# A change to a kernel

A Trainium2 kernel in raw Bass. Each change is traced through the code before it is run; then its result is given, and at the end why.

## The inputs

From the reference program:

~~~python
D_MODEL = 1024
BATCH = 1
SEQ = 1024
DEPTH = 1
CONV_CH = D_MODEL // 2
CONV_WIDTH = 31
DA_HEADS = 4
DA_HEAD_DIM = 64
DA_V_DIM = 2 * DA_HEAD_DIM
ATTN_W = DA_HEADS * DA_V_DIM
N_BRANCH = 2
COL_CONV = 2 * CONV_CH
COL_Q = DA_HEADS * 2 * DA_HEAD_DIM
COL_K = DA_HEADS * 2 * DA_HEAD_DIM
COL_V = ATTN_W
COL_GATE = N_BRANCH * D_MODEL
IN_COLS = COL_CONV + COL_Q + COL_K + COL_V + COL_GATE
N_GROUPS = 4
EXPERTS_PER_GROUP = 8
N_EXPERTS = N_GROUPS * EXPERTS_PER_GROUP
TOP_K_IN_GROUP = 2
D_EXPERT = D_MODEL // 2
Q_BLOCK = 128
ROW_BLOCK = 128
EPS = 1e-6
HEAD_DIM = 64
RWKV_HEADS = 4
RWKV_N = 64
RWKV_W = RWKV_HEADS * RWKV_N
RWKV_DECAY_RANK = 64
RWKV_AAA_RANK = 64
RWKV_GATE_RANK = 128
RWKV_LN_EPS = 64e-5
MLSTM_HEADS = 4
MLSTM_DV = 64
MLSTM_DK = 32
MLSTM_W = MLSTM_HEADS * MLSTM_DV
MLSTM_CONV = 4
MLSTM_CHUNK = 64
GATE_SOFTCAP = 15.0
SWA_Q_HEADS = 4
SWA_KV_HEADS = 2
SWA_WINDOW = 128
SWA_W = SWA_Q_HEADS * HEAD_DIM
SWA_KV_W = SWA_KV_HEADS * HEAD_DIM
FOX_HEADS = 4
def setup_inputs(seed=0):
    out = dict(first_inputs(seed))
    for name, value in second_inputs(seed + 1).items():
        if name != "x":
            out[name + "_2"] = value
    return out
def setup_inputs(seed=0):
    import zlib
    import numpy as np
    out = dict(_drawn_inputs(seed))
    spreads = {}
    factors = {'lambda_q1': 3.038,
     'b_router_group': 3.118,
     'b_router_expert': 3.335,
     'rwkv_w_up_2': 4.029,
     'rwkv_ln_b_2': 6.377,
     'mlstm_conv_b_2': 4.361,
     'mlstm_b_i_2': 8.0,
     'swa_sinks_2': 42.885,
     'ffn_conv_b_2': 5.223}
    for name, (base, spread) in spreads.items():
        noise = np.random.default_rng([zlib.crc32(name.encode()), seed]).standard_normal(out[name].shape)
        drawn = base * np.exp(spread * noise) if base else spread * noise
        out[name] = jnp.asarray(drawn.astype(out[name].dtype))
    for name, factor in factors.items():
        out[name] = (out[name] * factor).astype(out[name].dtype)
    return out
~~~

## The kernel

This version passes the check below. Parts that the changes do not touch are left out, as marked.

~~~python
import math
from contextlib import ExitStack
import numpy as np
import concourse.bass as bass
from concourse import mybir
F32 = mybir.dt.float32
F32R = mybir.dt.float32r
I32 = mybir.dt.int32
U32 = mybir.dt.uint32
ACT = mybir.ActivationFunctionType
ALU = mybir.AluOpType
AX = mybir.AxisListType.X
P = 128
S = 1024
D = 1024
NT = S // P
KT = D // P
HALF = 512
# ... lines 19 to 27 left out
FT = DE // P
ROWS = 2 * S + EXPERTS * P
BLOCKS = ROWS // P
COL_QKV, COL_GATE = 1024, 2560
RW = 256
CHUNK = 32
ML0, SW0, FX0, N_IN = 1024, 1800, 2312, 3084
WINDOW = 128
DFF = 2816
# ... lines 37 to 70 left out
        off = 0
# ... lines 72 to 97 left out
        self.ps = ctx.enter_context(nc.psum_tensor("banks", [P, 8, HALF], F32))
# ... lines 99 to 108 left out
        self.ident_r, self.causal_r, self.causal_t_r = (self.sb(self.ctx, f"{name}_r", [P, P], F32R) for name in ("ident", "causal", "causal_t"))
    def sem(self, name):
        self.sems.append(self.nc.alloc_semaphore(name))
        return self.sems[-1]
# ... lines 113 to 116 left out
    def sb(self, scope, name, shape, dt=F32, side=None):
        return scope.enter_context(self.nc.sbuf_tensor(name, shape, dt, side=side))
    def dram(self, name, shape, dt=F32):
        return self.nc.dram_tensor(name, shape, dt).ap()
    def const(self, name):
        table, a, b = CONST_PLACES[name]
        return self.tables[table][:, a:b]
    def vec(self, name, j=0, n=1):
        tile, row, _ = self.vplaces[name]
# ... lines 126 to 133 left out
    turned, lam_landed, lam_dot, lam_exp = K.sem("rows_turned"), K.sem("lam_landed"), K.sem("lam_dot"), K.sem("lam_exp")
    loads = 0
    with ExitStack() as scope, nc.Block() as block:
        rows = K.sb(scope, "vector_rows", [P, tiles, P])
# ... lines 138 to 141 left out
        sources = []
# ... lines 143 to 154 left out
        def _(sp):
            sp.dma_start(K.tables["shape_consts"][:], A["shape_consts"]).then_inc(const_landed, 16)
            for j, name in enumerate(("lambda_q1", "lambda_q2", "lambda_k1", "lambda_k2")):
                sp.dma_start(lam4[:, j, :], A[name].to_broadcast([P, HD])).then_inc(lam_landed, 16)
            sp.wait_ge(zeroed, 1)
            for dst, src in sources:
                sp.dma_start(dst, src).then_inc(landed, 16)
        @block.tensor
        def _(pe):
            pe.wait_ge(const_landed, 16)
            pe.wait_ge(landed, 16 * len(sources))
            for t in range(tiles):
                mm = nc.tensor.transpose(K.ps[:, 0, t * P:(t + 1) * P], rows[:, t, :], K.const("ident"))
            mm.then_inc(turned, 1)
# ... lines 169 to 195 left out
def norm_and_turn(K, tag, x, gain, hi, lo, room, landed=None, keep=None):
    nc = K.nc
    squared, meaned, rooted, rated, begun = (K.sem(f"{tag}_{n}") for n in ("squared", "meaned", "rooted", "rated", "begun"))
    scaled, turned, gained, rounded = (K.sem(f"{tag}_{n}") for n in ("scaled", "turned", "gained", "rounded"))
# ... lines 200 to 204 left out
        whole = room.rearrange("p (b k n) -> p b k n", b=2, k=KT)
# ... lines 206 to 208 left out
            def _(sp):
                sp.dma_start(keep.rearrange("(t p) d -> p t d", p=P), x[:]).then_inc(x_kept, 16)
                sp.wait_ge(x_kept, 16)
# ... lines 212 to 274 left out
def project_columns(K, tag, weight, h_hi, h_lo, units, slabs, gates=None, vector=None, stores=None, beside=None):
    nc = K.nc
    stores = stores or {}
    U, C = len(units), KT * len(slabs)
# ... lines 279 to 398 left out
        def _(pool):
            for n, m in enumerate(sizes):
                pool.wait_ge(rounded, n + 1)
                nc.gpsimd.tensor_tensor(w_lo[:, n % 2, 0:m], w[:, n % 2, 0:m], w_hi[:, n % 2, 0:m].bitcast(F32), ALU.subtract) \
                    .then_inc(split, 1)
# ... lines 404 to 424 left out
    def tokens(tile, lead=0):
        return lambda h: tile[:, lead + h * HALF:lead + (h + 1) * HALF]
# ... lines 427 to 447 left out
    summed, centred, squared, varied, rooted, ready = (K.sem(f"cn_{n}") for n in
        ("summed", "centred", "squared", "varied", "rooted", "ready"))
# ... lines 450 to 492 left out
def group_norm_and_turn(K, tag, src, groups, gain, dst, gate=None):
# ... lines 494 to 496 left out
    squared, summed, meaned, rooted, scaled, turned, kept = (K.sem(f"{tag}_{n}") for n in
        ("squared", "summed", "meaned", "rooted", "scaled", "turned", "kept"))
# ... lines 499 to 504 left out
        def _(act):
            with act.Fori(0, NT // 2) as i:
                for b in range(2):
                    act.wait_ge(summed, i * 2 + (b + 1))
                    nc.scalar.activation(sq[:, b, :], src[:, i * 2 + b, :], ACT.Square).then_inc(squared, 1)
            act.wait_ge(meaned, 1)
            nc.scalar.activation(rstd[:], ss[:], ACT.Sqrt).then_inc(rooted, 1)
# ... lines 512 to 560 left out
def part_rows(K, tag, jobs, slots=None):
# ... lines 562 to 568 left out
        def _(act):
            for n, (src, _, _) in enumerate(jobs):
                if n >= count:
                    act.wait_ge(stored[n % count], 32 * (n // count))
                nc.scalar.activation(hi[0:src.shape[0], n % count, :], src, ACT.Copy).then_inc(rounded, 1)
        @block.vector
        def _(dve):
            for n, (src, _, _) in enumerate(jobs):
                m = src.shape[0]
                dve.wait_ge(rounded, n + 1)
                nc.vector.tensor_tensor(lo[0:m, n % count, :], src, hi[0:m, n % count, :].bitcast(F32), ALU.subtract).then_inc(split, 1)
        @block.sync
        def _(sp):
            for n, (src, to_hi, to_lo) in enumerate(jobs):
                sp.wait_ge(split, n + 1)
                sp.dma_start(to_hi, hi[0:src.shape[0], n % count, :].bitcast(F32)).then_inc(stored[n % count], 16)
                sp.dma_start(to_lo, lo[0:src.shape[0], n % count, :].bitcast(F32)).then_inc(stored[n % count], 16)
            for b in range(count):
                sp.wait_ge(stored[b], 32 * len(range(b, len(jobs), count)))
CHUNKS = [(half, j, max(half * HALF, j * P), (half + 1) * HALF - max(half * HALF, j * P))
          for half in range(2) for j in range(4 * (half + 1))]
def soft_attention(K, tag, q_tiles, k_tiles, values, v_col, dv, o, o_col, paired, exps_room, turned_room, decay=None):
# ... lines 591 to 601 left out
    hi_made, lo_made, filled, scored, peaked, exped, combined, turned, kept, weighed, finished = (K.sem(f"{tag}_{n}") for n in
        ("hi_made", "lo_made", "filled", "scored", "peaked", "exped", "combined", "turned", "kept", "weighed", "finished"))
# ... lines 604 to 625 left out
            def _(pool):
                pool.wait_ge(filled, 1)
                for i in range(pairs):
                    for x in range(2):
                        if i:
                            pool.wait_ge(scored, 2 * (NT * i - 1) + x + 1)
                        pool.dma_start(k2[(1 - x) * HD:(1 - x) * HD + 2, x, :], decay[2 * i + x]).then_inc(decay_landed, 16)
# ... lines 633 to 758 left out
            def finish(u):
                i, t = units[u]
                dve.wait_ge(weighed, u + 1)
                place = o[:, t, o_col + i * outs * dv:o_col + (i + 1) * outs * dv]
                nc.vector.tensor_tensor(place.rearrange("p (x n) -> p x n", x=outs), out_bank(u).rearrange("p (x n) -> p x n", x=outs),
                                        share[:, 0:outs, t].unsqueeze(2).to_broadcast([P, outs, dv]), ALU.mult).then_inc(finished, 1)
# ... lines 765 to 889 left out
    meaned, rooted, scaled, turned, kept, routed, biased = (K.sem(f"r_{n}") for n in
        ("meaned", "rooted", "scaled", "turned", "kept", "routed", "biased"))
# ... lines 892 to 979 left out
        self.K = K
# ... lines 981 to 984 left out
    def load(self, sp, name, e, slots, free=None, split=None):
# ... lines 986 to 1001 left out
        def _(dve):
            nc.vector.memset(nothing[:], 0.0).then_inc(zeroed, 1)
        @block.sync
        def _(sp):
            sp.wait_ge(zeroed, 1)
            width = nothing.shape[1]
            sp.dma_start(results[sure * P:ROWS].rearrange("(p b) (c d) -> p (b c) d", p=P, d=width),
                         nothing[:].unsqueeze(1).to_broadcast([P, (BLOCKS - sure) * D // width, width])).then_inc(cleared, 16)
# ... lines 1010 to 1012 left out
    exped, peaked, chosen, counted, placed, zeroed, cleared, scattered = (K.sem(f"c_{n}") for n in
        ("exped", "peaked", "chosen", "counted", "placed", "zeroed", "cleared", "scattered"))
    with ExitStack() as scope, nc.Block() as block:
        sb = lambda name, shape, dt=F32: K.sb(scope, f"c_{name}", shape, dt)
# ... lines 1017 to 1028 left out
        tokens, zeros = sb("tokens", [P, NT], I32), sb("zeros", [P, BLOCKS], I32)
# ... lines 1030 to 1116 left out
        def _(sp):
            sp.wait_ge(owned, 1)
            first, second = (experts.expert(sp, expert_of_block, n) for n in range(2))
            experts.load(sp, "w_gate_e", first, range(4))
            experts.load(sp, "w_up_e", first, range(4, 8))
            experts.load(sp, "w_gate_e", second, range(8, 12))
        @block.scalar
        def _(act):
            act.wait_ge(peaked, 1)
            nc.scalar.activation(gexp[:], gexp[:], ACT.Exp).then_inc(exped, 1)
            act.wait_ge(peaked, 2)
            nc.scalar.activation(gap[:], gap[:], ACT.Exp).then_inc(exped, 1)
# ... lines 1129 to 1131 left out
            nc.tensor.matmul(K.ps[:, 0, 0:NT * EXPERTS], K.const("before"), both[:].rearrange("p t e -> p (t e)"),
                             start=True, stop=False, skip_group_check=True)
# ... lines 1134 to 1155 left out
    turned, x_rounded, x_kept, w_rounded, w_split, consumed = (K.sem(f"e_{n}") for n in
        ("turned", "x_rounded", "x_kept", "w_rounded", "w_split", "consumed"))
    silued, gated, mid_turned, mid_rounded, mid_kept, y_kept = (K.sem(f"e_{n}") for n in
        ("silued", "gated", "mid_turned", "mid_rounded", "mid_kept", "y_kept"))
# ... lines 1160 to 1224 left out
                    last = nc.tensor.transpose(x_banks[:, k, :], xb[:, b, k * P:(k + 1) * P], K.const("ident"))
# ... lines 1226 to 1244 left out
                    last = nc.tensor.transpose(mid_bank[:, k * P:(k + 1) * P], mid[:, k * P:(k + 1) * P], K.const("ident"))
# ... lines 1246 to 1268 left out
                last = nc.tensor.transpose(x_banks[:, k, :], xb[:, 0, k * P:(k + 1) * P], K.const("ident"))
# ... lines 1270 to 1372 left out
            def step(i, b):
                n = i * 2 + b
                for j in range(12):
                    if j == 3:
                        gate_up(n + 1, stream(i, b, 0)[0])
                    if j == 5:
                        split_mid(n + 1)
                    if j == 11:
                        split_x(n + 2, b)
                    split_w(*stream(i, b, j))
# ... lines 1383 to 1410 left out
        def _(act):
            square_rows(K, "a", act, x, junk, added, 0)
        @block.gpsimd
        def _(pool):
            for t in range(NT):
                for c in range(2):
                    pool.indirect_dma_start(y[:, t, c, :], None, results,
                                            bass.IndirectOffsetOnAxis(ap=dest[:, 2 * t + c:2 * t + c + 1], axis=0)) \
                        .then_inc(gathered[t // 2], 16)
# ... lines 1420 to 1432 left out
    turned, kept, staged = K.sem(f"{tag}_turned"), K.sem(f"{tag}_kept"), K.sem(f"{tag}_staged")
# ... lines 1434 to 1436 left out
        def _(dve):
            with dve.Fori(0, NT // 2) as i:
                for b in range(2):
                    dve.wait_ge(turned, i * 2 + (b + 1))
                    nc.vector.tensor_copy(stage[:, b, :], src[:, i * 2 + b, :]).then_inc(staged, 1)
# ... lines 1442 to 1462 left out
    begun = K.sem(f"{tag}_squaring")
# ... lines 1464 to 1468 left out
def project_and_add(K, tag, srcT, depth, weight, gain_row, x, y, src, out, squares=False):
# ... lines 1470 to 1697 left out
def prepare_mixers(K, Z, R):
    nc, A = K.nc, K.A
    CAP, DK = 15.0, 32
    filtered, silued, saved = (K.sem(f"q_{n}") for n in ("filtered", "silued", "saved"))
    const_landed = K.sem("q_const_landed")
    landed, biased, capped, decayed, logged, summed, turned, rows_saved, spread, revealed, spread_kept = (K.sem(f"q_{n}") for n in
        ("landed", "biased", "capped", "decayed", "logged", "summed", "turned", "rows_saved", "spread", "revealed", "spread_kept"))
    with ExitStack() as scope, nc.Block() as block:
        sb = lambda name, shape: K.sb(scope, f"q_{name}", shape)
# ... lines 1707 to 1740 left out
                mm = nc.tensor.transpose(K.ps[:, 1, 4 * i:4 * i + 4], keys[:, 0, i * P:(i + 1) * P], K.const("ident")[0:4, 0:4])
# ... lines 1742 to 1788 left out
def window_attention(K, tag, q_rows, k_rows, v, v_col, o, o_col):
    nc = K.nc
    dk, DV, N = HD, 64, 2 * NT
    loaded = [K.sem(f"{tag}_loaded{x}") for x in range(2)]
    scored, peaked, exped, rated, turned, turned_kept, weighed, stored = (K.sem(f"{tag}_{n}") for n in
        ("scored", "peaked", "exped", "rated", "turned", "turned_kept", "weighed", "stored"))
    begun, rows_filled = K.sem(f"{tag}_begun"), K.sem(f"{tag}_rows_filled")
    with ExitStack() as scope, nc.Block() as block:
# ... lines 1797 to 1814 left out
        def _(sp):
            with sp.Fori(0, 2) as i:
                for x in range(2):
                    row = sp.snap((i * 2 + x) * dk)
                    sp.wait_ge(weighed, i * N + (NT * x + 1))
                    sp.dma_start(qh[0:dk, x, :], q_rows[bass.ds(row, dk), :]).then_inc(loaded[x], 16)
                    sp.dma_start(kh[0:dk, x, :], k_rows[bass.ds(row, dk), :]).then_inc(loaded[x], 16)
# ... lines 1822 to 1840 left out
                        mm = nc.tensor.transpose(turn_bank(n)[:, j * P:(j + 1) * P], p[:, s, j * P:(j + 1) * P], K.const("ident"))
# ... lines 1842 to 1885 left out
        def _(act):
# ... lines 1887 to 1890 left out
            with act.Fori(0, 2) as i:
# ... lines 1892 to 1904 left out
                def finish(n):
                    x, t, _, _, s = place(n)
                    act.wait_ge(rated, i * N + (n + 1))
                    act.wait_ge(weighed, i * N + (n + NT + 2))
                    act.sem_inc(begun, 1)
                    nc.scalar.activation(o[:, t, bass.ds(i * (2 * DV) + (x * DV + o_col), DV)], out_bank(n), ACT.Copy,
                                         scale=share[:, s:s + 1]).then_inc(stored, 1)
# ... lines 1912 to 1919 left out
def mlstm_attention(K, tag, R, values, v_col, o, o_col):
    nc = K.nc
    HM, DK, DV = 4, 32, 64
# ... lines 1923 to 1925 left out
    filled, staged, scored, exped, mixed, weighed, rated, stored, fetching, begun = (K.sem(f"{tag}_{n}") for n in
# ... lines 1927 to 1941 left out
    with ExitStack() as scope, nc.Block() as block:
# ... lines 1943 to 1952 left out
        def _(pool):
            pool.wait_ge(filled, 1)
            with pool.Fori(0, HM // 2) as i:
                for x in range(2):
# ... lines 1957 to 1959 left out
                    for n, (q_part, k_part) in enumerate((("hi", "hi"), ("lo", "hi"), ("hi", "lo"), ("lo", "lo"))):
                        rows = slice(n * DK, (n + 1) * DK)
# ... lines 1962 to 1995 left out
            def step(i, x, more):
                scores(i, x, 1)
                weigh(i, x, 0)
                if more:
                    scores(*following(i, x), 0)
                weigh(i, x, 1)
# ... lines 2002 to 2004 left out
        def _(act):
# ... lines 2006 to 2012 left out
            def finish(i, x, half):
                for t in range(4 * half, 4 * half + 4):
                    act.wait_ge(rated, i * 16 + (8 * x + t + 1))
                    act.sem_inc(begun, 1)
                    nc.scalar.activation(o[:, t, bass.ds((i * 2 + x) * DV + o_col, DV)], K.ps[:, 6 + t % 2, 0:DV], ACT.Copy,
                                         scale=share[:, t % 2:t % 2 + 1]).then_inc(stored, 1)
            def step(i, x, more):
                exps(i, x, 1)
                finish(i, x, 0)
                if more:
                    exps(*following(i, x), 0)
                finish(i, x, 1)
# ... lines 2025 to 2049 left out
            def step(i, x, more):
                mix(i, x, 1)
                rate(i, x, 0)
                if more:
                    mix(*following(i, x), 0)
                rate(i, x, 1)
            mix(0, 0, 0)
            each_head(dve, step)
def mixer_columns(Z, D):
# ... lines 2059 to 2066 left out
    def leaving(name, col, count, scale=1.0, func=ACT.Copy):
# ... lines 2068 to 2080 left out
    for t in range(NT):
        tokens = slice(t * P, (t + 1) * P)
# ... lines 2083 to 2085 left out
class RwkvGates:
    ORDER = (6, 7, 2, 3, 0, 1, 4, 5)
    def __init__(self, K, scope, z, zm, W, scratch):
        self.K, self.z, self.zm, self.W, self.scratch = K, z, zm, W, scratch
# ... lines 2090 to 2092 left out
        self.scored, self.cut, self.m_saved, self.m_loaded, self.solved, self.t_saved = (K.sem(f"rm_{n}") for n in
            ("scored", "cut", "m_saved", "m_loaded", "solved", "t_saved"))
        self.up, self.g_up = K.sb(scope, "rg_up", [P, RW]), K.sb(scope, "rg_g_up", [P, RW])
        self.rows = K.sb(scope, "rm_rows", [P, CHUNK, CHUNK])
# ... lines 2097 to 2102 left out
    def on_tensor(self, pe, u):
        K, nc, zm = self.K, self.K.nc, self.zm
# ... lines 2105 to 2113 left out
        if u == 3:
            pe.wait_ge(self.loaded, 48)
            pe.wait_ge(self.squashed, 2)
            low_rank(slice(0, 64)).then_inc(self.projected, 1)
        if u == 5:
            pe.wait_ge(self.gated, 2)
            low_rank(slice(64, P)).then_inc(self.projected, 1)
        if u == 7:
            pe.wait_ge(self.squares, 1)
            pe.wait_ge(self.gated, 4)
            pair_sums().then_inc(self.summed, 1)
        if u == 12:
            pe.wait_ge(self.squares, 2)
            pe.wait_ge(self.rooted, 1)
            pair_sums().then_inc(self.summed, 1)
        if u == 15:
            pe.wait_ge(self.spent, 1)
            each_bank(lambda j: self.g_up[:, j * P:(j + 1) * P], lambda j, tokens: zm[:, 7, tokens]).then_inc(self.projected, 1)
        if u in (17, 18):
            for t in range(4 * (u - 17), 4 * (u - 17) + 4):
# ... lines 2134 to 2137 left out
                for h in range(4):
                    rows = slice(64 * (h % 2), 64 * (h % 2) + 64)
                    tokens = slice(t * P, (t + 1) * P)
                    bank = 4 + 2 * (t % 2) + h % 2
                    mm = nc.tensor.matmul(K.ps[:, bank, (h // 2) * P:(h // 2 + 1) * P], self.W["kk"][rows, h // 2, tokens],
                                          self.W["b"][rows, h // 2, tokens], start=True, stop=True)
                mm.then_inc(self.scored, 1)
    def leave_banks(self, pe):
        pe.wait_ge(self.cut, NT)
    def on_scalar(self, act, n):
        K, nc, zm, A = self.K, self.K.nc, self.zm, self.K.A
# ... lines 2149 to 2155 left out
        if n == 2:
            act.wait_ge(self.mixed, 2)
            nc.scalar.activation(zm[0:64, 6, :], zm[0:64, 6, :], ACT.Tanh).then_inc(self.squashed, 1)
            nc.scalar.activation(zm[:, 7, :], zm[:, 7, :], ACT.Sigmoid).then_inc(self.squashed, 1)
# ... lines 2160 to 2166 left out
        if n == 8:
            act.wait_ge(self.summed, 1)
# ... lines 2169 to 2172 left out
        if n == 13:
            act.wait_ge(self.summed, 2)
            nc.scalar.activation(self.tmp, self.c, ACT.Exp, scale=-1.0).then_inc(self.exped, 1)
            act.drain()
            nc.scalar.activation(self.c, self.c, ACT.Exp).then_inc(self.exped, 1)
        if n == 16:
            act.wait_ge(self.projected, 3)
            act.wait_ge(self.spent, 1)
            for j in range(2):
                nc.scalar.activation(self.W["g"][:, j, :], self.banks()[:, j, :], ACT.Copy).then_inc(self.gated, 1)
        if n == 21:
            act.wait_ge(self.cut, NT)
            for q in range(4):
                for half in range(2):
                    tokens = slice(q * CHUNK, (q + 1) * CHUNK)
                    act.dma_start(self.scratch["minus"].rearrange("(c u) t s -> c t u s", c=4)[q, :, 16 * half:16 * half + 16, :],
                                  self.c[tokens, half, HALF:].rearrange("t (u s) -> t u s", s=CHUNK)).then_inc(self.m_saved, 16)
        if n == 22:
            act.wait_ge(self.m_saved, 16 * 8)
            act.dma_start(self.rows[:], self.scratch["minus"]).then_inc(self.m_loaded, 16)
        if n == 34:
            act.wait_ge(self.solved, 1)
            act.dma_start(self.scratch["inverse"], self.inverse()).then_inc(self.t_saved, 16)
        if n == 35:
            act.wait_ge(self.t_saved, 16)
    def inverse(self):
        return self.c[:, 1, :].rearrange("p (u t) -> p u t", t=CHUNK)
    def on_vector(self, dve, kept):
        K, nc, z, zm, W = self.K, self.K.nc, self.z, self.zm, self.W
        ts, tt, stt = nc.vector.tensor_scalar, nc.vector.tensor_tensor, nc.vector.scalar_tensor_tensor
        tmp, a, c, lw = self.tmp, self.a, self.c, self.lw
        r, k, v, kk, within = zm[:, 0:2, :], zm[:, 2:4, :], zm[:, 4:6, :], W["kk"], zm[:, 6, :]
        def mix(place):
# ... lines 2206 to 2210 left out
            for j in range(tile, tile + 2):
                stt(zm[:, j, :], zm[:, j, :], K.vec("rwkv_mu_2", j), z[:, j, 1:S + 1], ALU.mult, ALU.add).then_inc(self.mixed, 1)
# ... lines 2213 to 2219 left out
        tt(tmp, kk[:], kk[:], ALU.mult).then_inc(self.squares, 1)
# ... lines 2221 to 2246 left out
        tt(a, kk[:], a, ALU.mult)
        dve.wait_ge(self.exped, 3)
        dve.drain()
        tt(a, a, tmp, ALU.mult)
        tt(kk[:], kk[:], lw, ALU.mult)
        tt(k, k, tmp, ALU.mult)
        tt(r, r, c, ALU.mult)
# ... lines 2254 to 2262 stand in the diff
            masked = c[:, t % 2, 0:HALF].rearrange("p (h n) -> p h n", h=4)
            dve.wait_ge(self.scored, t + 1)
            for e in range(2):
                scores = K.ps[:, 4 + 2 * (t % 2) + e, 0:2 * P].rearrange("p (j n) -> p j n", j=2)
                stt(masked[:, e::2, :], scores, -1.0, below, ALU.mult, ALU.mult)
            dve.drain()
            nc.vector.tensor_reduce(self.minus(t), masked.rearrange("p h (c s) -> p h s c", s=CHUNK), AX, ALU.add).then_inc(self.cut, 1)
    def on_vector_last(self, dve):
        nc, rows, inv = self.K.nc, self.rows, self.inverse()
        prod = self.c[:, 0, :].rearrange("p (u t) -> p u t", t=CHUNK)
# ... lines 2273 to 2275 left out
        nc.vector.memset(self.c[:, 1, 0::CHUNK + 1], 1.0)
        for t in range(1, CHUNK):
            dve.drain()
            nc.vector.tensor_tensor(prod[:, 0:t, 0:t], rows[:, t, 0:t].unsqueeze(1).to_broadcast([P, t, t]),
                                    inv[:, 0:t, 0:t], ALU.mult)
            dve.drain()
            nc.vector.tensor_reduce(inv[:, 0:t, t], prod[:, 0:t, 0:t], AX, ALU.add)
        dve.drain()
        dve.sem_inc(self.solved, 1)
# ... lines 2285 to 2487 stand in the diff
    summed, centred, squared, meaned, rooted = (K.sem(f"rf_{n}") for n in ("summed", "centred", "squared", "meaned", "rooted"))
    with ExitStack() as scope, nc.Block() as block:
        sq = K.sb(scope, "rf_sq", [P, 2, S])
        var = K.sb(scope, "rf_var", [P, 2, S])
        def banks(n):
            return K.ps[:, n:n + 4, :].rearrange("p (j h) n -> p j (h n)", j=2)
        @block.tensor
        def _(pe):
            for n, src in enumerate((y, sq)):
                if n:
                    pe.wait_ge(squared, 1)
                for j in range(2):
                    for h in range(2):
                        mm = nc.tensor.matmul(K.ps[:, 4 * n + 2 * j + h, :], K.const("pair"), src[:, j, h * HALF:(h + 1) * HALF],
                                              start=True, stop=True)
                mm.then_inc(summed, 1)
        @block.vector
        def _(dve):
            stt = nc.vector.scalar_tensor_tensor
            dve.wait_ge(summed, 1)
            stt(y[:], banks(0), -1.0 / 64, y[:], ALU.mult, ALU.add).then_inc(centred, 1)
            dve.wait_ge(summed, 2)
# ... lines 2510 to 2522 left out
        def _(act):
            act.wait_ge(centred, 1)
            nc.scalar.activation(sq[:], y[:], ACT.Square).then_inc(squared, 1)
            act.wait_ge(meaned, 1)
            nc.scalar.activation(var[:], var[:], ACT.Sqrt).then_inc(rooted, 1)
def first_block(K, x, x_landed):
    x_dram = K.A["x"].rearrange("o s d -> (o s) d")
    rows, results = K.dram("expert_rows", (S, D)), K.dram("expert_results", (ROWS, D))
    table = K.dram("expert_table", (ROWS, 1), I32)
    flat = x[:].rearrange("p t d -> p (t d)")
    with ExitStack() as right, ExitStack() as scope:
        h_hi, h_lo = (K.sb(right, f"h1_{part}", [P, KT, S], F32R, side="right") for part in ("hi", "lo"))
        conv = K.sb(scope, "conv", [P, CT, S])
        nothing, cleared = K.sb(scope, "nothing", [P, 256]), K.sem("e_cleared")
        with ExitStack() as inner:
            whole = K.sb(inner, "n1_whole", [P, 2 * D])
# ... lines 2539 to 2569 left out
def mixers(K, h_hi, h_lo, h_scope, y_scope):
    nc = K.nc
    both = ("hi", "lo")
    R = {name: K.dram(name, (RW, S)) for name in ("fox_q", "fox_k", "swa_q", "swa_k", "mlstm_o")}
    R["values"], R["band"] = K.dram("mixer_values", (S, 3 * RW)), K.dram("window_band", (4, 3 * P))
    mlstm = {f"{r}_{part}": K.dram(f"mlstm_{r}_{part}", (P, S)) for r in "qk" for part in both}
    decay, mlstm["rise"] = K.dram("fox_decay", (4, 2, S)), K.dram("mlstm_rise", (4, 2, S))
    scratch = {n: K.dram(f"rwkv_{n}", (P, CHUNK, CHUNK)) for n in ("minus", "inverse")}
    targets = {name: [[(R[name][j * P:(j + 1) * P], slice(0, P))] for j in range(2)] for name in ("fox_q", "fox_k", "swa_q", "mlstm_o")}
    targets["swa_k"] = [[(R["swa_k"][(2 * g + r) * HD:(2 * g + r + 1) * HD], slice(g * HD, (g + 1) * HD)) for g in range(2) for r in range(2)]]
    targets["values"] = R["values"]
    with ExitStack() as scope:
        sb = lambda name, shape: K.sb(scope, name, shape)
        Z = {"mlstm": sb("z_mlstm", [P, 2, 3 + S]), "gates": sb("z_gates", [4, 3, S])}
        K.tables["rwkv_consts"] = sb("rwkv_table", [P, K.A["rwkv_consts"].shape[1]])
# ... lines 2585 to 2591 stand in the diff
                def _(dve):
                    nc.vector.memset(z[:, :, 0:1], 0.0)
                    nc.vector.memset(Z["mlstm"][:, :, 0:3], 0.0)
                @block.sync
                def _(sp):
                    sp.dma_start(K.tables["rwkv_consts"][:], K.A["rwkv_consts"]).then_inc(table_landed, 16)
                    sp.wait_ge(table_landed, 16)
            units, slabs, stores = mixer_columns(Z, targets)
            with ExitStack() as shadow:
                beside = RwkvGates(K, shadow, z, zm, W, scratch)
# ... lines 2602 to 2604 left out
            yT = K.sb(y_scope, "yT", [P, KT, S], side="right")
            rwkv_chunks(K, zm, W, scratch, zm[:, 6:8, :])
# ... lines 2607 to 2637 left out
def build(nc, A, out):
    with ExitStack() as ctx:
        K = Kernel(nc, A, out, ctx)
        K.place_vectors()
        x_kept, x_mixed = K.dram("x_kept", (S, D)), K.dram("x_mixed", (S, D))
        h_scope, y_scope = ctx.enter_context(ExitStack()), ctx.enter_context(ExitStack())
        with ExitStack() as scope:
# ... lines 2645 to 2649 left out
            whole = K.sb(scope, "n3_whole", [P, 2 * D])
# ... lines 2651 to 2670 left out
def kernel(**inputs):
# ... lines 2672 to 2677 left out
    for name, a in given.items():
        arrays[f"in_{name}_dram"] = a
        A[name] = nc.dram_tensor(f"in_{name}_dram", a.shape, mybir.dt.from_np(a.dtype), kind="ExternalInput").ap()
# ... lines 2681 to 2684 left out
~~~

## The check

Each version is built for the chip and then run in the instruction-level simulator with its race detector on. The run must end, and the outputs must be finite and agree with the reference within bounds. A version can fail by a data race, a semaphore race, a deadlock, NaN or inf, wrong values, a read of memory that it has not written, or a refusal by the build. The simulator fills memory that was never written with NaN and refuses most reads of bytes that still belong to an earlier tile.

## Change 1, to the kernel above

~~~diff
--- before.py
+++ after.py
@@ -2254,9 +2254,7 @@
         dve.drain()
         dve.wait_ge(self.summed, 2)
         tt(W["bonus"], self.banks(), v, ALU.mult).then_inc(self.spent, 1)
-        for half in range(2):
-            nc.vector.tensor_copy(W["whole"][:].rearrange("p (j e) n -> p e j n", e=2)[:, half],
-                                  c[64 * half:64 * half + 64, :, CHUNK - 1::CHUNK])
+        nc.vector.tensor_copy(W["whole"][:], c[:, :, CHUNK - 1::CHUNK])
         dve.drain()
         below = K.const("chunk_below").unsqueeze(1).to_broadcast([P, 2, P])
         for t in range(NT):
@@ -2285,203 +2283,209 @@
 def rwkv_chunks(K, zm, W, scratch, y):
     nc = K.nc
     H, N = 4, 64
-    (staged, shifted, turned, tokens_kept, scored, masked, crossed, x_kept, solved, uw_kept, moved, queried, h_kept, g_kept, q_kept,
-     stepped, s_kept, y_ready, y_kept, begun, summed, own_kept, cleared, solve_loaded) = (K.sem(f"rs_{n}") for n in
-        ("staged", "shifted", "turned", "tokens_kept", "scored", "masked", "crossed", "x_kept", "solved", "uw_kept", "moved", "queried",
-         "h_kept", "g_kept", "q_kept", "stepped", "s_kept", "y_ready", "y_kept", "begun", "summed", "own_kept", "cleared", "solve_loaded"))
+    (turned, tokens_kept, scored, masked, crossed, x_kept, solved, uw_kept, queried, q_kept, moved, low_kept, high_kept, summed,
+     own_kept, stepped, s_kept, spread, y_ready, y_kept, cleared, solve_loaded) = (K.sem(f"rs_{n}") for n in
+        ("turned", "tokens_kept", "scored", "masked", "crossed", "x_kept", "solved", "uw_kept", "queried", "q_kept", "moved", "low_kept",
+         "high_kept", "summed", "own_kept", "stepped", "s_kept", "spread", "y_ready", "y_kept", "cleared", "solve_loaded"))
     with ExitStack() as scope, nc.Block() as block:
         sb = lambda name, shape: K.sb(scope, f"rs_{name}", shape)
-        feat = [sb(f"feat{x}", [N, 5, H, P]) for x in range(2)]
         solve = sb("solve", [P, H * NT, P])
-        inv = [sb(f"inv{x}", [P, H, P]) for x in range(2)]
         bk = sb("bk", [P, 2, H, N])
         vt = sb("vt", [P, H, N])
         xk = sb("xk", [P, H, 2 * N])
         uw = sb("uw", [P, H, 2 * N])
-        m2, n1, n2 = sb("m2", [P, H, P]), sb("n1", [P, H, P]), sb("n2", [P, H, P])
-        grow = [sb(f"grow{x}", [N, 4, H, N]) for x in range(2)]
-        add = [sb(f"add{x}", [N, 4, H, N]) for x in range(2)]
-        q = [sb(f"q{x}", [N, H, P]) for x in range(2)]
-        own = [W["spare"][0:N, x, 0:H * P].rearrange("p (h n) -> p h n", h=H) for x in range(2)]
-        state = sb("state", [N, 2, H, N])
-        sources = (W["b"], zm[:, 2:4, :], zm[:, 4:6, :], W["kk"], zm[:, 0:2, :])
-        COPIES = len(sources)
+        m2, n12 = sb("m2", [P, H, P]), sb("n12", [P, 2, H, P])
+        grow = sb("grow", [P, 2, 4, 2, P])
+        add = sb("add", [P, 2, 4, 2, N])
+        q = sb("q", [P, 2, 2, P])
+        own = sb("own", [P, 2, 2, P])
+        state, diagonal = sb("state", [P, 2, 2, N]), sb("diagonal", [P, 2, 2, P])
+        kept_plus, grown = sb("kept_plus", [P, 2, N]), sb("grown", [P, 2, N])
+        b, k, v, kk, r = W["b"], zm[:, 2:4, :], zm[:, 4:6, :], W["kk"], zm[:, 0:2, :]
+        def side(e):
+            return slice(64 * e, 64 * e + 64)
+        def tokens(t):
+            return slice(t * P, (t + 1) * P)
+        def chunk_rows(g):
+            return slice(g * CHUNK, (g + 1) * CHUNK)
         def heads(bank, n):
             return K.ps[:, bank, 0:H * n].rearrange("p (h n) -> p h n", h=H)
-        def chunk_rows(g):
-            return slice(g * CHUNK, (g + 1) * CHUNK)
-        def each_tile(eng, step):
-            step(0, 0, False, True)
-            with eng.Fori(0, NT // 2 - 1) as i:
-                for x in range(2):
-                    step(i * 2 + (x + 1), 1 - x, True, True)
-            step(NT - 1, 1, True, False)
+        def pair(bank, n, off=0):
+            return K.ps[:, bank, off:off + 2 * n].rearrange("p (j n) -> p j n", j=2)
+        def moves(what, e):
+            return K.ps[side(e), 0:4, what * P:(what + 1) * P].rearrange("p g (j n) -> p g j n", j=2)
         @block.sync
         def _(sp):
             sp.wait_ge(cleared, 1)
-            for q in range(4):
-                sp.dma_start(solve[q * CHUNK:(q + 1) * CHUNK, :, q * CHUNK:(q + 1) * CHUNK],
-                             scratch["inverse"].rearrange("(c u) t s -> c t u s", c=4)[q]).then_inc(solve_loaded, 16)
+            for c in range(4):
+                sp.dma_start(solve[chunk_rows(c), :, chunk_rows(c)],
+                             scratch["inverse"].rearrange("(c u) t s -> c t u s", c=4)[c]).then_inc(solve_loaded, 16)
             sp.wait_ge(solve_loaded, 64)
-        @block.gpsimd
-        def _(pool):
-            pool.wait_ge(solve_loaded, 64)
-            with pool.Fori(0, NT // 2) as i:
-                for x in range(2):
-                    t = i * 2 + x
-                    pool.wait_ge(summed, t + 1)
-                    pool.wait_ge(q_kept, t + 1)
-                    pool.sem_inc(begun, 1)
-                    for s, src in enumerate(sources):
-                        nc.gpsimd.tensor_copy(feat[x][:, s, 0::2, :], src[0:64, :, bass.ds(t * P, P)]).then_inc(staged, 1)
-                    nc.gpsimd.tensor_copy(inv[x][:], solve[:, bass.ds(t * H, H), :]).then_inc(staged, 1)
         @block.tensor
         def _(pe):
             mm = nc.tensor.matmul
-            pe.sem_inc(summed, 2)
-            def by_token(t, x):
-                b, k, v, kk, r = (feat[x][:, s] for s in range(5))
-                pe.wait_ge(staged, t * (COPIES + 1) + (COPIES + 1))
-                pe.wait_ge(shifted, t * COPIES + COPIES)
-                pe.wait_ge(g_kept, t + 1)
-                pe.wait_ge(h_kept, t + 1)
-                pe.sem_inc(begun, 1)
+            def by_token(t):
+                pe.wait_ge(low_kept, 2 * t)
+                pe.wait_ge(high_kept, 2 * t)
                 for n, src in enumerate((b, k, v, kk)):
-                    for h in range(H):
-                        last = nc.tensor.transpose(K.ps[:, n // 2, (n % 2) * RW + h * N:(n % 2) * RW + (h + 1) * N],
-                                                   src[:, h, :], K.const("ident")[0:N, 0:N])
+                    for j in range(2):
+                        last = nc.tensor.transpose(K.ps[:, n // 2, (n % 2) * RW + j * P:(n % 2) * RW + (j + 1) * P],
+                                                   src[:, j, tokens(t)], K.const("ident"))
                 last.then_inc(turned, 1)
-                pe.wait_ge(q_kept, t + 2)
-                pe.sem_inc(begun, 1)
+                pe.wait_ge(q_kept, t)
+                pe.wait_ge(own_kept, t)
                 for n, (left, right) in enumerate(((k, kk), (b, r), (k, r))):
-                    for h in range(H):
-                        last = mm(heads(2 + n, P)[:, h], left[:, h, :], right[:, h, :], start=True, stop=True)
-                    last.then_inc(scored, 1)
-            def cross(t, x):
-                pe.wait_ge(masked, t * 3 + 1)
-                pe.wait_ge(tokens_kept, t * 3 + 3)
-                pe.wait_ge(own_kept, t + 1)
+                    bank, off = (4, 0) if n == 0 else (2, (n - 1) * 2 * P)
+                    for j in range(2):
+                        for e in range(2):
+                            last = mm(pair(bank + e, P, off)[:, j], left[side(e), j, tokens(t)], right[side(e), j, tokens(t)],
+                                      start=True, stop=True)
+                    if n != 1:
+                        last.then_inc(scored, 1)
+            def cross(t):
+                pe.wait_ge(tokens_kept, 3 * t + 3)
+                pe.wait_ge(masked, 4 * t + 2)
                 for h in range(H):
-                    last = mm(heads(5, N)[:, h], m2[:, h, :], vt[:, h, :], start=True, stop=True)
+                    last = mm(heads(0, N)[:, h], m2[:, h, :], vt[:, h, :], start=True, stop=True)
                 last.then_inc(crossed, 1)
-            def solve_chunks(t, x):
+            def solve_chunks(t):
+                if t == 0:
+                    pe.wait_ge(solve_loaded, 64)
                 pe.wait_ge(x_kept, t + 1)
                 for h in range(H):
-                    last = mm(heads(1, 2 * N)[:, h], inv[x][:, h, :], xk[:, h, :], start=True, stop=True)
+                    last = mm(heads(1, 2 * N)[:, h], solve[:, t * H + h, :], xk[:, h, :], start=True, stop=True)
                 last.then_inc(solved, 1)
-            def move(t, x):
-                pe.wait_ge(masked, t * 3 + 3)
+            def move(t):
+                pe.wait_ge(masked, 4 * t + 4)
                 pe.wait_ge(uw_kept, t + 1)
-                for h in range(H):
-                    last = mm(heads(4, P)[0:N, h], uw[:, h, N:2 * N], n1[:, h, :], start=True, stop=True)
+                for j in range(2):
+                    for e in range(2):
+                        last = mm(pair(4, P)[side(e), j], uw[:, 2 * j + e, N:2 * N], n12[:, 0, 2 * j + e, :], start=True, stop=True)
                 last.then_inc(queried, 1)
-                for g in range(4):
-                    for h in range(H):
-                        last = mm(heads(g, N)[0:N, h], uw[chunk_rows(g), h, N:2 * N], bk[chunk_rows(g), 0, h, :], start=True, stop=True)
-                for g in range(4):
-                    for h in range(H):
-                        out = K.ps[0:N, g, RW + h * N:RW + (h + 1) * N]
-                        mm(out, bk[chunk_rows(g), 0, h, :], uw[chunk_rows(g), h, 0:N], start=True, stop=False)
-                        last = mm(out, bk[chunk_rows(g), 1, h, :], vt[chunk_rows(g), h, :], start=False, stop=True)
+                for j in range(2):
+                    for e in range(2):
+                        for g in range(4):
+                            rows, h = chunk_rows(g), 2 * j + e
+                            mm(moves(0, e)[:, g, j], uw[rows, h, N:2 * N], bk[rows, 0, h, :], start=True, stop=True)
+                for j in range(2):
+                    for n, (left, right) in enumerate(((bk[:, 0], uw[:, :, 0:N]), (bk[:, 1], vt))):
+                        for e in range(2):
+                            for g in range(4):
+                                rows, h = chunk_rows(g), 2 * j + e
+                                last = mm(moves(1, e)[:, g, j], left[rows, h, :], right[rows, h, :], start=(n == 0), stop=(n == 1))
                 last.then_inc(moved, 1)
-            def sum_own(t, x):
-                for h in range(H):
-                    mm(heads(5, P)[0:N, h], vt[:, h, :], n2[:, h, :], start=True, stop=False)
-                    last = mm(heads(5, P)[0:N, h], uw[:, h, 0:N], n1[:, h, :], start=False, stop=True)
+            def sum_own(t):
+                for j in range(2):
+                    for n, left in enumerate((vt, uw[:, :, 0:N])):
+                        for e in range(2):
+                            last = mm(pair(5, P)[side(e), j], left[:, 2 * j + e, :], n12[:, 1 - n, 2 * j + e, :],
+                                      start=(n == 0), stop=(n == 1))
                 last.then_inc(summed, 1)
-            def state_step(t, x, g):
+            def state_step(t, g):
+                n = 4 * t + g
                 if g == 0:
-                    pe.wait_ge(q_kept, t + 3)
-                    pe.wait_ge(g_kept, t + 2)
-                    pe.wait_ge(h_kept, t + 2)
-                    pe.wait_ge(y_kept, t * 2 + 2)
-                pe.wait_ge(s_kept, t * 4 + (g + 1))
-                pe.sem_inc(begun, 1)
-                for h in range(H):
-                    mm(heads(7, N)[0:N, h], grow[x][:, g, h, :], state[:, g % 2, h, :], start=True, stop=False)
-                    last = mm(heads(7, N)[0:N, h], K.const("ident")[0:N, 0:N], add[x][:, g, h, :], start=False, stop=True)
+                    pe.wait_ge(low_kept, 2 * t + 2)
+                    pe.wait_ge(high_kept, 2 * t + 2)
+                pe.wait_ge(s_kept, n + 1)
+                for j in range(2):
+                    last = mm(pair(7, N)[:, j], grow[:, t % 2, g, j, :], state[:, n % 2, j, :], start=True, stop=True)
                 last.then_inc(stepped, 1)
-                for h in range(H):
-                    last = mm(heads(6, P)[0:N, h, chunk_rows(g)], state[:, g % 2, h, :], q[x][:, h, chunk_rows(g)],
-                              start=True, stop=True)
+                pe.wait_ge(spread, 2 * n + 2)
+                if g == 0:
+                    pe.wait_ge(q_kept, t + 1)
+                    pe.wait_ge(y_kept, t)
+                for j in range(2):
+                    last = mm(pair(6, P)[:, j, chunk_rows(g)], diagonal[:, n % 2, j, :], q[:, t % 2, j, chunk_rows(g)], start=True, stop=True)
                 if g == 3:
                     last.then_inc(y_ready, 1)
-            def step(t, x, before, _):
+            for t in range(NT + 1):
                 for g, prepare in enumerate((by_token, cross, solve_chunks, move)):
-                    prepare(t, x)
-                    if before:
-                        state_step(t - 1, 1 - x, g)
-                sum_own(t, x)
-            each_tile(pe, step)
-            for g in range(4):
-                state_step(NT - 1, 1, g)
+                    if t < NT:
+                        prepare(t)
+                    if t:
+                        state_step(t - 1, g)
+                if t < NT:
+                    sum_own(t)
         @block.scalar
         def _(act):
-            act.sem_inc(own_kept, 1)
-            def step(t, x, _, __):
-                act.wait_ge(turned, t + 1)
-                nc.scalar.activation(bk[:], K.ps[:, 0, :].rearrange("p (s h n) -> p s h n", s=2, h=H), ACT.Copy).then_inc(tokens_kept, 1)
-                nc.scalar.activation(vt[:], K.ps[:, 1, 0:RW].rearrange("p (h n) -> p h n", h=H), ACT.Copy).then_inc(tokens_kept, 1)
-                nc.scalar.activation(xk[:, :, N:2 * N], K.ps[:, 1, RW:2 * RW].rearrange("p (h n) -> p h n", h=H),
-                                     ACT.Copy).then_inc(tokens_kept, 1)
-                act.wait_ge(crossed, t + 1)
-                nc.scalar.activation(xk[:, :, 0:N], heads(5, N), ACT.Copy).then_inc(x_kept, 1)
-                act.wait_ge(solved, t + 1)
-                nc.scalar.activation(uw[:], heads(1, 2 * N), ACT.Copy, scale=-1.0).then_inc(uw_kept, 1)
-                act.wait_ge(summed, t + 3)
-                nc.scalar.activation(own[x], heads(5, P)[0:N], ACT.Copy).then_inc(own_kept, 1)
-            each_tile(act, step)
+            copy = lambda out, src, scale=1.0: nc.scalar.activation(out, src, ACT.Copy, scale=scale)
+            def spread_state(n):
+                act.wait_ge(s_kept, n + 1)
+                for e in range(2):
+                    copy(diagonal[side(e), n % 2, :, side(e)], state[side(e), n % 2]).then_inc(spread, 1)
+            act.wait_ge(cleared, 1)
+            spread_state(0)
+            for t in range(NT + 1):
+                n = 4 * (t - 1)
+                if t < NT:
+                    act.wait_ge(turned, t + 1)
+                    copy(bk[:], K.ps[:, 0, :].rearrange("p (s h n) -> p s h n", s=2, h=H)).then_inc(tokens_kept, 1)
+                    copy(vt[:], K.ps[:, 1, 0:RW].rearrange("p (h n) -> p h n", h=H)).then_inc(tokens_kept, 1)
+                    copy(xk[:, :, N:2 * N], K.ps[:, 1, RW:2 * RW].rearrange("p (h n) -> p h n", h=H)).then_inc(tokens_kept, 1)
+                if t:
+                    spread_state(n + 1)
+                if t < NT:
+                    act.wait_ge(crossed, t + 1)
+                    copy(xk[:, :, 0:N], heads(0, N)).then_inc(x_kept, 1)
+                if t:
+                    spread_state(n + 2)
+                if t < NT:
+                    act.wait_ge(solved, t + 1)
+                    copy(uw[:], heads(1, 2 * N), -1.0).then_inc(uw_kept, 1)
+                if t:
+                    spread_state(n + 3)
+                if t < NT:
+                    act.wait_ge(moved, t + 1)
+                    copy(grow[side(1), t % 2, :, :, side(1)], moves(0, 1)).then_inc(high_kept, 1)
+                    copy(add[side(1), t % 2], moves(1, 1)).then_inc(high_kept, 1)
+                if t and t < NT:
+                    spread_state(n + 4)
+                if t < NT:
+                    act.wait_ge(summed, t + 1)
+                    copy(own[:, t % 2], pair(5, P)).then_inc(own_kept, 1)
         @block.vector
         def _(dve):
             tt = nc.vector.tensor_tensor
+            nc.vector.memset(state[:, 0], 0.0).then_inc(s_kept, 1)
+            nc.vector.memset(grow[:], 0.0)
+            nc.vector.memset(diagonal[:], 0.0)
             nc.vector.memset(solve[:], 0.0).then_inc(cleared, 1)
-            dve.sem_inc(y_kept, 2)
-            dve.sem_inc(q_kept, 2)
-            dve.sem_inc(g_kept, 1)
-            dve.sem_inc(h_kept, 1)
-            nc.vector.memset(state[:, 0], 0.0).then_inc(s_kept, 1)
-            above = K.const("chunk_above").unsqueeze(1).to_broadcast([P, H, P])
-            upto = K.const("chunk_upto").unsqueeze(1).to_broadcast([P, H, P])
-            def shift(t, x):
-                dve.wait_ge(summed, t + 1)
-                dve.sem_inc(begun, 1)
-                for s, src in enumerate(sources):
-                    nc.vector.tensor_copy(feat[x][:, s, 1::2, :], src[64:P, :, bass.ds(t * P, P)]).then_inc(shifted, 1)
+            above = K.const("chunk_above").unsqueeze(1).to_broadcast([P, 2, P])
+            upto = K.const("chunk_upto").unsqueeze(1).unsqueeze(1).to_broadcast([P, 2, 2, P])
             def keep_state(t, g):
-                dve.wait_ge(stepped, t * 4 + (g + 1))
-                dve.sem_inc(begun, 1)
-                tt(state[:, (g + 1) % 2], heads(7, N)[0:N],
-                   W["whole"][:, :, bass.ds(t * 4 + g, 1)].to_broadcast([N, H, N]), ALU.mult).then_inc(s_kept, 1)
-            def finish(t, x):
-                dve.wait_ge(own_kept, t + 2)
-                dve.wait_ge(y_ready, t + 1)
-                dve.sem_inc(begun, 1)
-                for half in range(2):
-                    tt(y[64 * half:64 * half + 64, :, bass.ds(t * P, P)], own[x][:, half::2, :], heads(6, P)[0:N, half::2],
-                       ALU.add).then_inc(y_kept, 1)
-            def step(t, x, before, after):
-                for n, (dst, mask) in enumerate(((m2, above), (n1, upto), (n2, upto))):
-                    dve.wait_ge(scored, t * 3 + (n + 1))
-                    tt(dst[:], heads(2 + n, P), mask, ALU.mult).then_inc(masked, 1)
-                if before:
+                n = 4 * t + g
+                if g == 0:
+                    dve.wait_ge(low_kept, 2 * t + 2)
+                    dve.wait_ge(high_kept, 2 * t + 2)
+                tt(kept_plus[:], state[:, n % 2], add[:, t % 2, g], ALU.add)
+                dve.wait_ge(stepped, n + 1)
+                dve.drain()
+                tt(grown[:], pair(7, N), kept_plus[:], ALU.add)
+                dve.drain()
+                tt(state[:, (n + 1) % 2], grown[:], W["whole"][:, :, n:n + 1].to_broadcast([P, 2, N]), ALU.mult).then_inc(s_kept, 1)
+                dve.drain()
+            for t in range(NT + 1):
+                if t < NT:
+                    dve.wait_ge(scored, 2 * t + 1)
+                    for e in range(2):
+                        tt(m2[:, e::2, :], pair(4 + e, P), above, ALU.mult).then_inc(masked, 1)
+                    dve.wait_ge(scored, 2 * t + 2)
+                    for e in range(2):
+                        tt(n12[:, :, e::2, :], K.ps[:, 2 + e, :].rearrange("p (s j n) -> p s j n", s=2, j=2), upto, ALU.mult).then_inc(masked, 1)
+                if t:
                     for g in range(3):
                         keep_state(t - 1, g)
-                if after:
-                    shift(t + 1, 1 - x)
-                dve.wait_ge(queried, t + 1)
-                tt(q[x][:], heads(4, P)[0:N], feat[x][:, 4], ALU.add).then_inc(q_kept, 1)
-                dve.wait_ge(moved, t + 1)
-                tt(grow[x][:], K.ps[0:N, 0:4, 0:RW].rearrange("p g (h n) -> p g h n", h=H),
-                   K.const("ident")[0:N, 0:N].unsqueeze(1).unsqueeze(1).to_broadcast([N, 4, H, N]), ALU.add).then_inc(g_kept, 1)
-                nc.vector.tensor_copy(add[x][:], K.ps[0:N, 0:4, RW:2 * RW].rearrange("p g (h n) -> p g h n", h=H)).then_inc(h_kept, 1)
-                if before:
+                if t < NT:
+                    dve.wait_ge(queried, t + 1)
+                    tt(q[:, t % 2], pair(4, P), r[:, :, tokens(t)], ALU.add).then_inc(q_kept, 1)
+                    dve.wait_ge(moved, t + 1)
+                    nc.vector.tensor_copy(grow[side(0), t % 2, :, :, side(0)], moves(0, 0)).then_inc(low_kept, 1)
+                    nc.vector.tensor_copy(add[side(0), t % 2], moves(1, 0)).then_inc(low_kept, 1)
+                if t:
                     keep_state(t - 1, 3)
-                    finish(t - 1, 1 - x)
-            shift(0, 0)
-            each_tile(dve, step)
-            for g in range(4):
-                keep_state(NT - 1, g)
-            finish(NT - 1, 1)
+                    dve.wait_ge(own_kept, t)
+                    dve.wait_ge(y_ready, t)
+                    tt(y[:, :, tokens(t - 1)], own[:, (t - 1) % 2], pair(6, P), ALU.add).then_inc(y_kept, 1)
 def rwkv_finish(K, y, W, out):
     nc = K.nc
     eps = 64e-5
@@ -2585,7 +2589,7 @@
         with ExitStack() as inner:
             z = Z["rwkv"] = K.sb(inner, "z_rwkv", [P, 8, 1 + S])
             zm = K.sb(inner, "rwkv_zm", [P, 8, S])
-            W = {"kk": K.sb(inner, "rwkv_kk", [P, 2, S]), "whole": K.sb(inner, "rwkv_whole", [64, 4, S // CHUNK])}
+            W = {"kk": K.sb(inner, "rwkv_kk", [P, 2, S]), "whole": K.sb(inner, "rwkv_whole", [P, 2, S // CHUNK])}
             table_landed = K.sem("rwkv_table_landed")
             with nc.Block() as block:
                 @block.vector
~~~

### Trace

1. The hunks in order.
   - `on_vector`: `W["whole"]` is filled by one copy from `c`, laid out [P, 2, 32].
   - `rwkv_chunks` semaphores: staged, shifted, `h_kept`, `g_kept` and `begun` go; `low_kept`, `high_kept`, `spread` come.
   - Buffers: `feat`, `inv` and the `W["spare"]` view go; `n12`, two-slot `grow/add/q/own`, `state`, `diagonal`, `kept_plus`, `grown` come, with head h = 2j+e on partitions 64e.
   - Pool block removed; PE, ACT and DVE are unrolled over t = 0..8.
   - PSUM: banks 0,1 transposes; 0 crossed; 1 solved; 2,3 n1/n2 scores; 4,5 m2 scores; 4 queried; 0–3 moves; 5 own; 6 y; 7 state.
   - `mixers`: the `rwkv_whole` shape becomes [P, 2, 32].

2. `nc.vector.tensor_copy(W["whole"][:], c[:, :, CHUNK - 1::CHUNK])`: source and destination are both [128, 2, 32]. The old form sent half e, index j to head 2j+e; the new one keeps e on the partition. Overwriting of `c` by `masked` comes after the `dve.drain()`. Whether a left-out line still uses the old shape cannot be seen.

3. Space. Removed bytes per partition: feat 20480, inv 4096, m2/n1/n2 6144, grow 8192, add 8192, q 4096, state 2048. New ones: m2 and n12 6144, grow 8192, add 4096, q 2048, own 2048, state 1024, diagonal 2048, two of 512. The total falls.

4. Transposes. `src[:, j, tokens(t)]` is [128,128]; column j*128+64e+n equals h*64+n, so `"p (s h n)"` reads the right heads. b,k fill bank 0, v,kk bank 1. At t=0 the waits are for 0. At t=1 they are `low_kept` 2 and `high_kept` 2, so the reads of moves(0) in banks 0–3 are finished.

5. Scores. n=0 goes to bank 4+e, n=1,2 to bank 2+e at column offsets 0 and 256. Could two row tiles meet in one bank? e selects both the row tile and the bank, so no; that is the case the Trainium skill's PSUM page warns about between TensorE writes. `scored` rises by 2 per t; DVE waits 2t+1 and 2t+2. Bank 4 reuse waits `q_kept` t and bank 5 `own_kept` t. DVE reads `K.ps[:, 2 + e, :]` as (s j n) into `n12[:, :, e::2, :]`: s=0 is (b,r), the old n1; s=1 the old n2. `masked` rises by 4: `cross` needs 4t+2, `move` 4t+4.

6. Banks 0 and 1 within one tile. `cross` overwrites bank 0 after `tokens_kept` 3t+3, so bk, vt and xk are out. `solve_chunks` overwrites bank 1 after that and after `x_kept`. `move` writes 0–3 after `uw_kept` t+1 and `masked` 4t+4. Every earlier reader is finished.

7. Moves. Row tile g writes bank g, so different row tiles again stay in different banks. Output partitions 64e make two column tiles. Accumulation in `moves(1, e)`: per j the order is n=0 for e=0 then e=1, followed by n=1 for both. Does e=1's start clear e=0's open group in the same bank? The PSUM page makes the cleared region bank × the quadrants written; 0–63 and 64–127 are disjoint, so the bits survive. j=1 starts only after j=0 has stopped. `sum_own` in bank 5 has the same shape. The group check (`skip_group_check` exists) is unseen; if it ignored partitions it might object.

8. Evacuation: DVE reads partitions 0–63 of banks 0–3 and ACT 64–127, possibly together. Is this a bank conflict? The same page says that different quadrants of a bank may be accessed at once. PE meanwhile uses 5, 6 and 7.

9. State recurrence. The old `grow` carried the identity and PE added `add`. Now `pair(7)` = grow.T·state, and DVE adds `state + add`, then multiplies by `whole`: the same value. The off-diagonal blocks of `grow` and `diagonal` are memset; ACT's first write waits `cleared` 1, on the last of DVE's in-order memsets. PE reads `grow` only after both kept waits. DVE's dependent operations are separated by `dve.drain()`.

10. Counts for n=4t+g. `s_kept` is 1 after the memset and n+1 before step n. `spread` is waited at 2n+2 with two copies per state. ACT does spread 0 first, then 1–4 in trip 1, 5–8 in trip 2, and 29, 30, 31 in trip 8: 32 in all, one per step.

11. Deadlock, trip t=1. PE: by_token(1), step 0, cross, step 1, solve, step 2, move, step 3, sum_own. Step 0 needs s_kept 1 and spread 2, already done. DVE masks, then keep 0 needs `stepped` 1. ACT's spread 1 follows the token copies, which need only `turned`. Step 1 thus runs; spread 2 follows the crossed copy, which precedes step 1 on PE. Spread 3 follows the uw copy, from solve before step 2. Step 3 needs keep 2, before DVE's `queried` wait, and spread 3, before ACT's `moved` wait. Spread 4 needs keep 3, after step 3, itself after `move`. ACT then takes `summed`. No cycle. Trip 8 has only steps 28–31, keeps and spreads 29–31; `y_ready` 8 and `own_kept` 8 are reached.

12. Reuse of `state[(n+1)%2]` at keep n: its readers are PE step n-1, DVE and ACT spread n-1. DVE waits `stepped` n+1; PE issued step n's matmul after waiting spread 2(n-1)+2 in step n-1. Ordered. `diagonal[n%2]`: the last PE read is y of n-2; spread n waits s_kept n+1, which needed `stepped` n, completed after that read since matmuls complete in program order.

13. Reuse of `grow/add/q/own` slots by t over t-2. `moved` t+1 comes after steps of t-2 on PE and after `masked` 4t+4, which DVE issues after finishing t-2. `own`: ACT's write waits `summed` t+1, later than that `masked`. `bk`, `vt`, `xk`, `uw` are rewritten after turned t+1 or later, issued after sum_own(t-1). `n12` likewise follows `scored`.

14. Bank 6: step g=0 waits `y_kept` t, one increment per tile. `y` is written to tokens t-1 with `own` plus bank 6. Bank 7 is rewritten only after s_kept, following the `grown` read.

15. Operands. DVE's two-SBUF-input operations start at partition 0 in both inputs; no Pool instruction remains. `solve` is now read directly by PE, with `solve_loaded` 64 waited at t=0. Each semaphore except the DMA one has a single incrementing engine, and the DMA wait uses the full 64.

16. Weighing: no race, cycle or wrong index was found. The riskiest new access is ACT's read of `state` for `diagonal`, against DVE's rewrite, closed by `pe.wait_ge(spread, 2 * n + 2)` ahead of the next `stepped`. The remaining doubts are the interleaved column-tile groups and unseen uses of `W["whole"]`. The forecast is that it should pass.

Verdict before the run: it passes the check (chance of passing: 77 in 100).

### Result

The version passed the check. It also gave the right result on a Trainium2 chip.

## Why change 1 passed

A near version failed with a data race:

~~~text
RaceCondition: Single-core race (core 0)
READ(rs_grow) without proper synchronization with prior op WRITE(rs_grow) which is Activation instruction #1217, but this READ is only synchronized with Activation instructions through #1216.
Prior Instruction I-10944 : ACT Activation wait:S[rs_moved]>=8 out=[dt.float32@rs_grow_set+132160:[[2048, 64], [128, 8], [1, 64]]] in=[dt.float32@banks_set+262144:[[4096, 64], [512, 4], [1, 128]], 0, 1, 0] func=ActivationFunctionType.Copy  update:S[rs_high_kept]++1
[cut]
~~~

From that version to this one:

~~~diff
--- before.py
+++ after.py
@@ -2384,4 +2384,7 @@
             def state_step(t, g):
                 n = 4 * t + g
+                if g == 0:
+                    pe.wait_ge(low_kept, 2 * t + 2)
+                    pe.wait_ge(high_kept, 2 * t + 2)
                 pe.wait_ge(s_kept, n + 1)
                 for j in range(2):
~~~

The easiest place to break is the last tile's state step. `grow` has two writers: DVE fills partitions 0–63 and raises `low_kept`; ACT fills 64–127 and raises `high_kept`. PE reads both halves in `state_step`.

For tiles 0 to 6, `by_token(t + 1)` has already waited for both counts at 2(t+1) before `state_step(t, 0)`. At t = 8 `if t < NT` skips `by_token`, so `state_step(7, 0)` has only its own waits. `pe.wait_ge(high_kept, 2 * t + 2)`, here 16, keeps it right.

The near version lacks that pair of waits. Its message names the ACT write of `rs_grow` under `rs_moved` >= 8, the t = 7 copy. The output offset, 132160 - 64*2048 = 1088, is slot 1 at column 64. The reader is not printed; it is likely the `grow[:, t % 2, g, j, :]` matmul with t = 7, g = 0.

`s_kept` 29 does not help: it comes from DVE's `keep_state(6, 3)`, which orders DVE's own low copies but waits for no t = 7 ACT copy. The last ACT instruction known to PE, #1216, is likely the second copy of `spread_state(27)`, just ahead of the `grow` copy.

The rule, from the message and the code: a PE read needs a wait that covers the ACT write. The near version on a chip: not run.

The trace in hindsight. The forecast was right. Step 9 decided it: "PE reads `grow` only after both kept waits" is the fact that the near version lacks. The step did not notice that `by_token` gives the same cover for tiles 0 to 6 and that only tile 7 depends on the added lines. Step 16 ranked ACT's `state` read as riskiest; the near version's failure was on `grow`.

Step 11 has a wrong count: "keeps and spreads 29–31". Trip 8 runs four keeps, n = 28 to 31, and three spreads, 29 to 31; its conclusion stands.

The build and the run settle step 7's doubt about the group check and step 2's about unseen uses of `W["whole"]`; the latter had rested on lines not shown.

To carry over. When an unrolled pipeline reads a buffer filled by two engines, check the wait on each of them in the last trip, where a skipped stage such as `by_token` no longer supplies it.
